# A change to a kernel

A Trainium2 kernel in Tile for eight cores. Each change is traced through the code before it is run; then its result is given, and at the end why.

## The inputs

From the reference program:

~~~python
D_MODEL = 1024
BATCH = 1
SEQ = 256
DEPTH = 2
HEAD_DIM = D_MODEL // 8
DILATED_CONFIGS = ((128, 1), (512, 4), (2048, 16))
N_GROUPS = len(DILATED_CONFIGS)
N_SLOT_HEADS = 4
N_ATTN_HEADS = N_GROUPS * N_SLOT_HEADS
QKV_WIDTH = 3 * N_ATTN_HEADS * HEAD_DIM
ATTN_WIDTH = N_SLOT_HEADS * HEAD_DIM
N_MEM = 256
N_MEM_HEADS = 4
MEM_WIDTH = N_MEM_HEADS * HEAD_DIM
N_FOURIER_GROUPS = 4
FOURIER_GROUP_DIM = HEAD_DIM
FOURIER_WIDTH = N_FOURIER_GROUPS * FOURIER_GROUP_DIM
MIX_WIDTH = ATTN_WIDTH + MEM_WIDTH
D_FF = ((8 * D_MODEL // 3 + 255) // 256) * 256
N_EXPERTS = 8
TOP_K = 2
D_FF_EXPERT = 7 * D_MODEL // 2
ALPHA = (2.0 * DEPTH) ** 0.25
BETA = (8.0 * DEPTH) ** -0.25
LN_EPS = 1e-5
NEG_INF = -1e30
N_EVEN = (DEPTH + 1) // 2
N_ODD = DEPTH // 2
kernel_name = "hybrid_dilated_fourier_memory_moe_encoder"
~~~

The reference program's inputs, by name, type and shape, before any split over the cores:

~~~text
x: bfloat16 [1, 256, 1024]
mem: bfloat16 [1, 256, 1024]
a_w_in: bfloat16 [1, 1024, 5120]
a_w_mem_kv: bfloat16 [1, 1024, 1024]
a_w_out: bfloat16 [1, 1024, 1024]
a_ln1_g: bfloat16 [1, 1024]
a_ln1_b: bfloat16 [1, 1024]
a_ffn_gate: bfloat16 [1, 1024, 2816]
a_ffn_up: bfloat16 [1, 1024, 2816]
a_ffn_down: bfloat16 [1, 2816, 1024]
a_ln2_g: bfloat16 [1, 1024]
a_ln2_b: bfloat16 [1, 1024]
b_w_in: bfloat16 [1, 1024, 1024]
b_fourier_g: bfloat16 [1, 4, 128]
b_w_mem_kv: bfloat16 [1, 1024, 1024]
b_w_out: bfloat16 [1, 1024, 1024]
b_ln1_g: bfloat16 [1, 1024]
b_ln1_b: bfloat16 [1, 1024]
b_router_w: bfloat16 [1, 1024, 8]
b_router_b: bfloat16 [1, 8]
b_moe_gate: bfloat16 [1, 8, 1024, 3584]
b_moe_up: bfloat16 [1, 8, 1024, 3584]
b_moe_down: bfloat16 [1, 8, 3584, 1024]
b_ln2_g: bfloat16 [1, 1024]
b_ln2_b: bfloat16 [1, 1024]
~~~

## The kernel

This version passes the check below. Parts that the changes do not touch are left out, as marked.

~~~python
import numpy as np
import concourse.bass as bass
from concourse import mybir
F32 = mybir.dt.float32
BF = mybir.dt.bfloat16
I32 = mybir.dt.int32
ALU = mybir.AluOpType
AF = mybir.ActivationFunctionType
AX = mybir.AxisListType
GROUPS = [list(range(8))]
ALL = ("core_a", "core_b", "hbm")
ALPHA = float(4.0 ** 0.25)
EPS = 1e-5
BIG = 1e34
def input_shard_spec():
    return {
        "a_ffn_gate": (None, None, ALL),
        "a_ffn_up": (None, None, ALL),
        "a_ffn_down": (None, ALL, None),
        "b_moe_gate": (None, ALL, None, None),
        "b_moe_up": (None, ALL, None, None),
        "b_moe_down": (None, ALL, None, None),
    }
def _bf16(a):
    import ml_dtypes
    return np.ascontiguousarray(a).astype(ml_dtypes.bfloat16)
def _constants():
    p = np.arange(128)
    ident = np.eye(128, dtype=np.float32)
# ... lines 30 to 71 left out
def kernel(tc, ins, outs):
    nc = tc.nc
    common_np, core_b_np, core_f_np = _constants()
    cst_common = nc.inline_tensor(common_np, name="cst_common")
    cst_core_b = nc.inline_tensor(core_b_np, name="cst_core_b")
    cst_core_f = nc.inline_tensor(core_f_np, name="cst_core_f")
    V, A, P, S, G = nc.vector, nc.scalar, nc.tensor, nc.sync, nc.gpsimd
    pid = nc.partition_id()
    ismem = nc.snap((pid + 2) // 8, min_val=0, max_val=1)
    par = nc.snap(pid % 2, min_val=0, max_val=1)
    grp = nc.snap(pid % 4, min_val=0, max_val=3)
    half = nc.snap(pid // 4, min_val=0, max_val=1)
    from contextlib import ExitStack
    with ExitStack() as es:
        keep = es.enter_context(tc.sbuf_pool(name="keep", bufs=1))
        psp = es.enter_context(tc.psum_pool(name="psp", bufs=4))
        def pbig():
            return psp.tile([128, 512], F32, tag="big", name="pbig")
        def ph():
            return psp.tile([128, 512], F32, tag="h", name="ph")
        def phb():
            return psp.tile([128, 1024], BF, tag="h", name="phb")
        cmn = keep.tile([128, 1154], BF, name="cmn")
        cb = keep.tile([128, 1024], BF, name="cb")
        cf = keep.tile([128, 152], F32, name="cf")
# ... lines 97 to 100 left out
        identf = cf[:, 24:152]
        BLK, XO = 24576, 6 * 24576 + 16384
        arena = es.enter_context(tc.sbuf_pool(name="arena", bufs=1))
        cur = {}
        def at(region, shape, dt, name):
            n = int(np.prod(shape[1:])) * (2 if dt == BF else 4)
            o = cur.get(region, region)
            cur[region] = o + (n + 31) // 32 * 32
            return arena.tile(shape, dt, name=name, offset=o)
        wg = [arena.tile([128, 8, 512], BF, name=f"wg{j}", offset=j * BLK) for j in range(4)]
        wu = [arena.tile([128, 8, 512], BF, name=f"wu{j}", offset=j * BLK + 8192) for j in range(4)]
        wd = [arena.tile([128, 4, 1024], BF, name=f"wd{j}", offset=j * BLK + 16384) for j in range(4)]
        R4, R5, R6, RX = 4 * BLK, 5 * BLK, 6 * BLK, XO + 8192
        gb = keep.tile([128, 72], F32, name="gb")
        ones = keep.tile([128, 128], F32, name="ones")
        V.memset(ones[:], 1.0 / 1024.0)
        epsc = keep.tile([128, 1], F32, name="epsc")
        V.memset(epsc[:], EPS)
        xres = keep.tile([128, 8, 32], F32, name="xres")
        k2T = keep.tile([128, 256], BF, name="k2T")
        v2 = keep.tile([128, 2, 128], BF, name="v2")
        w2in = at(XO, [128, 8, 256], BF, "w2in")
        w2out = at(XO, [128, 2, 1024], BF, "w2out")
        rw = keep.tile([128, 8, 8], BF, name="rw")
        rwf = keep.tile([128, 8, 8], F32, name="rwf")
        src = keep.tile([128, 8, 8, 32], BF, name="src")
        recv = keep.tile([128, 8, 256], BF, name="recv")
        every = keep.tile([128, 8, 256], BF, name="every")
        lgx = keep.tile([8, 8, 32], F32, name="lgx")
        lgs = keep.tile([8, 32], F32, name="lgs")
        pay = keep.tile([128, 256], BF, name="pay")
        zt = keep.tile([128, 8, 32], F32, name="zt")
        sq = keep.tile([128, 8, 32], F32, name="sq")
        st = keep.tile([128, 64], F32, name="st")
        ms = keep.tile([128, 64], F32, name="ms")
        tm = keep.tile([128, 64], F32, name="tm")
        def rsqrt(o, i):
            A.activation(out=o, in_=i, func=AF.Ln, bias=epsc[:, 0:1], scale=1.0)
            A.activation(out=o, in_=o, func=AF.Exp, scale=-0.5)
        def table(silu):
            A.preload_act_table_set("silu_and_others" if silu else "natural_log_exp_and_others")
        def a2a():
            with tc.collective(replica_groups=GROUPS, shared_outs=[recv[:]], sems=1) as cc:
                (sem,) = cc.sems
                inc = cc.remote_dma_broadcast_einops(
                    recv[:], src[:].rearrange("p s b t -> p s (b t)"), remote_sem=sem,
                    rearrange="R p S f -> S p R f")
                cc.wait_inc(sem, inc, acquire=[recv[:]])
        def ag(dst, s, pat="R p f -> S p R f"):
            with tc.collective(replica_groups=GROUPS, shared_outs=[dst], sems=1) as cc:
                (sem,) = cc.sems
                inc = cc.remote_dma_broadcast_einops(dst, s, remote_sem=sem, repeat=pat)
                cc.wait_inc(sem, inc, acquire=[dst])
        def agx(extra=False):
            dst = every[:].rearrange("p b (r t) -> p b r t", r=8)
            with tc.collective(replica_groups=GROUPS, shared_outs=[every[:], lgx[:]] if extra else [every[:]],
                               sems=2 if extra else 1) as cc:
                if extra:
                    inc2 = cc.remote_dma_broadcast_einops(lgx[:], lgs[:], remote_sem=cc.sems[1],
                                                          repeat="R p f -> S p R f")
                inc = cc.remote_dma_broadcast_einops(dst, pay[:, 0:256].rearrange("p (b t) -> p b t", b=8),
                                                     remote_sem=cc.sems[0], repeat="R p b t -> S p b R t")
                if extra:
                    cc.wait_inc(cc.sems[1], inc2, acquire=[lgx[:]])
                cc.wait_inc(cc.sems[0], inc, acquire=[every[:]])
        def layernorm(gi, bi, want_bf=True):
            ps = pbig()
            for r in range(8):
                P.matmul(ps[:, 0:256], lhsT=ident, rhs=recv[:, r, :], start=r == 0, stop=r == 7)
            zf = zt[:].rearrange("p b t -> p (b t)")
            V.scalar_tensor_tensor(out=zf, in0=xres[:].rearrange("p b t -> p (b t)"), scalar=ALPHA,
                                   in1=ps[:, 0:256], op0=ALU.mult, op1=ALU.add)
            A.activation(out=sq[:].rearrange("p b t -> p (b t)"), in_=zf, func=AF.Square)
            V.tensor_reduce(out=st[:, 0:32], in_=zt[:].rearrange("p b t -> p t b"), axis=AX.X, op=ALU.add)
            V.tensor_reduce(out=st[:, 32:64], in_=sq[:].rearrange("p b t -> p t b"), axis=AX.X, op=ALU.add)
            p2 = pbig()
            P.matmul(p2[:, 0:64], lhsT=ones[:], rhs=st[:], start=True, stop=True)
            V.tensor_copy(ms[:], p2[:, 0:64])
            V.tensor_tensor(out=tm[:, 0:32], in0=ms[:, 0:32], in1=ms[:, 0:32], op=ALU.mult)
            V.tensor_tensor(out=tm[:, 32:64], in0=ms[:, 32:64], in1=tm[:, 0:32], op=ALU.subtract)
            rsqrt(tm[:, 0:32], tm[:, 32:64])
            bc = lambda ap: ap.unsqueeze(1).to_broadcast([128, 8, 32])
            bg = lambda ap: ap.unsqueeze(2).to_broadcast([128, 8, 32])
            V.tensor_tensor(out=sq[:], in0=zt[:], in1=bc(ms[:, 0:32]), op=ALU.subtract)
            V.tensor_tensor(out=zt[:], in0=sq[:], in1=bc(tm[:, 0:32]), op=ALU.mult)
            V.tensor_tensor(out=sq[:], in0=zt[:], in1=bg(gb[:, gi * 8:gi * 8 + 8]), op=ALU.mult)
            if want_bf:
                V.tensor_tensor(out=pay[:, 0:256].rearrange("p (b t) -> p b t", b=8), in0=sq[:],
                                in1=bg(gb[:, bi * 8:bi * 8 + 8]), op=ALU.add)
            V.tensor_tensor(out=xres[:], in0=sq[:], in1=bg(gb[:, bi * 8:bi * 8 + 8]), op=ALU.add)
        def final():
            fin = arena.tile([32, 1024], BF, name="fin", offset=2 * BLK)
            for j in range(2):
                pt = ph()
                for i in range(4):
                    b = 4 * j + i
                    P.transpose(pt[0:32, i * 128:(i + 1) * 128], xres[:, b, :], identf)
                if j == 0:
                    V.tensor_copy(fin[:, 0:512], pt[0:32, :])
                else:
                    A.activation(out=fin[:, 512:1024], in_=pt[0:32, :], func=AF.Copy)
            allf = arena.tile([32, 8, 1024], BF, name="allf", offset=BLK)
            ag(allf[:], fin[:])
            S.dma_start(out=outs[0][0].rearrange("(r p) d -> p r d", p=32), in_=allf[:])
        def evac_y(j, ps):
            o = src[:, :, 2 * j:2 * j + 2, :].rearrange("p s b t -> p b s t")
            i = ps[:].rearrange("p (b s t) -> p b s t", b=2, s=8)
            if j % 2 == 0:
                V.tensor_copy(o, i)
            else:
                A.activation(out=o, in_=i, func=AF.Copy)
        if True:
            xr = at(R4, [128, 2, 1024], BF, "xr")
            mr = at(R4, [128, 2, 1024], BF, "mr")
# ... lines 215 to 217 left out
            wo = at(R5, [128, 2, 1024], BF, "wo")
            w2kv = at(R5, [128, 8, 256], BF, "w2kv")
            gr = at(R6, [72, 128], BF, "gr")
            V.memset(gr[:], 0.0)
            fg = at(R6, [128, 8, 352], BF, "fg")
            fu = at(R6, [128, 8, 352], BF, "fu")
            fd = at(RX, [128, 3, 1024], BF, "fd")
            table(False)
            S.dma_start(out=xr[:], in_=ins["x"][0].rearrange("(t p) d -> p t d", p=128))
            S.dma_start(out=cmn[:], in_=cst_common[:, :])
            win = ins["a_w_in"][0].rearrange("(c p) f -> p c f", p=128)
            wmk = ins["a_w_mem_kv"][0].rearrange("(c p) f -> p c f", p=128)
            S.dma_start(out=wq[:], in_=win[:, :, bass.ds(pid * 256 + ismem * 3072, 256)])
            S.dma_start(out=mr[:], in_=ins["mem"][0].rearrange("(t p) d -> p t d", p=128))
            S.dma_start(out=cf[:], in_=cst_core_f[bass.ds(pid, 1), :, :].rearrange("o p f -> (o p) f"))
            S.dma_start(out=wk[:], in_=win[:, :, bass.ds(pid * 256 + 1536, 256)], cond=pid < 6,
                        bounds_check="skip_entire_dma")
            S.dma_start(out=wk[:], in_=wmk[:, :, bass.ds(par * 256, 256)], cond=pid >= 6,
                        bounds_check="skip_entire_dma")
            S.dma_start(out=wv[:], in_=win[:, :, bass.ds(pid * 256 + 3072, 256)], cond=pid < 6,
                        bounds_check="skip_entire_dma")
            S.dma_start(out=wv[:], in_=wmk[:, :, bass.ds(par * 256 + 512, 256)], cond=pid >= 6,
                        bounds_check="skip_entire_dma")
            S.dma_start(out=cb[:], in_=cst_core_b[bass.ds(pid, 1), :, :].rearrange("o p f -> (o p) f"))
            S.dma_start(out=wo[:], in_=ins["a_w_out"][0, bass.ds(par * 256 + ismem * 512, 256), :].rearrange(
                "(c p) d -> p c d", p=128))
            for i, k in enumerate(("a_ln1_g", "a_ln1_b", "a_ln2_g", "a_ln2_b", "b_ln1_g", "b_ln1_b", "b_ln2_g",
                                   "b_ln2_b")):
                S.dma_start(out=gr[i * 8:(i + 1) * 8, :], in_=ins[k][0].rearrange("(b p) -> b p", p=128))
            S.dma_start(out=gr[64:65, 0:8], in_=ins["b_router_b"][:, :])
            S.dma_start(out=gr[65:66, :], in_=ins["b_fourier_g"][0, bass.ds(grp, 1), :])
            wkv = ins["b_w_mem_kv"][0].rearrange("(c p) f -> p c f", p=128)
            S.dma_start(out=w2kv[:, :, 0:128], in_=wkv[:, :, bass.ds(grp * 128, 128)])
            S.dma_start(out=w2kv[:, :, 128:256], in_=wkv[:, :, bass.ds(grp * 128 + 512, 128)])
            S.dma_start(out=fg[:], in_=ins["a_ffn_gate"][0].rearrange("(c p) f -> p c f", p=128))
            S.dma_start(out=fu[:], in_=ins["a_ffn_up"][0].rearrange("(c p) f -> p c f", p=128))
            S.dma_start(out=fd[:, 0:2, :], in_=ins["a_ffn_down"][0, 0:256, :].rearrange("(c p) d -> p c d", p=128))
            S.dma_start(out=fd[0:96, 2, :], in_=ins["a_ffn_down"][0, 256:352, :])
            w2i = ins["b_w_in"][0].rearrange("(c p) f -> p c f", p=128)
            S.dma_start(out=w2in[:, :, 0:128], in_=w2i[:, :, bass.ds(grp * 128, 128)])
            S.dma_start(out=w2in[:, :, 128:256], in_=w2i[:, :, bass.ds(grp * 128 + 512, 128)])
            S.dma_start(out=w2out[:, 0, :], in_=ins["b_w_out"][0, bass.ds(grp * 128, 128), :])
            S.dma_start(out=w2out[:, 1, :], in_=ins["b_w_out"][0, bass.ds(grp * 128 + 512, 128), :])
            S.dma_start(out=rw[:], in_=ins["b_router_w"][0].rearrange("(c p) e -> p c e", p=128))
            mg = ins["b_moe_gate"][0, 0].rearrange("(c p) f -> p c f", p=128)
            mu = ins["b_moe_up"][0, 0].rearrange("(c p) f -> p c f", p=128)
            md = ins["b_moe_down"][0, 0].rearrange("(c p) d -> p c d", p=128)
            def load_block(j):
                S.dma_start(out=wg[j][:], in_=mg[:, :, j * 512:(j + 1) * 512])
                S.dma_start(out=wu[j][:], in_=mu[:, :, j * 512:(j + 1) * 512])
                if j < 6:
                    S.dma_start(out=wd[j][:], in_=md[:, j * 4:(j + 1) * 4, :])
            for j in range(4):
                load_block(j)
            xmT = at(R5, [128, 2, 8, 256], BF, "xmT")
            for i, r in ((0, xr), (1, mr)):
                for t in range(2):
                    pt = phb()
                    for c in range(8):
                        P.transpose(pt[:, c * 128:(c + 1) * 128], r[:, t, c * 128:(c + 1) * 128], ident)
                    o = xmT[:, i, :, t * 128:(t + 1) * 128]
                    iv = pt[:].rearrange("p (c f) -> p c f", c=8)
                    if t == 0:
                        V.tensor_copy(o, iv)
                    else:
                        A.activation(out=o, in_=iv, func=AF.Copy)
# ... lines 284 to 310 left out
            for t in range(2):
                s_ = pbig()
                for h in range(2):
                    P.matmul(s_[:, h * 256:(h + 1) * 256], lhsT=qT[:, h, t * 128:(t + 1) * 128], rhs=kT[:, h, :],
                             start=True, stop=True)
                for h in range(2):
                    V.scalar_tensor_tensor(out=sc[:, t, h, :], in0=cb[:, t * 256:(t + 1) * 256], scalar=cf[:, h:h + 1],
                                           in1=s_[:, h * 256:(h + 1) * 256], op0=ALU.mult, op1=ALU.add)
                V.tensor_reduce(out=ml[:, t * 2:t * 2 + 2], in_=sc[:, t, :, :], axis=AX.X, op=ALU.max)
                V.tensor_scalar(out=nm[:, t * 2:t * 2 + 2], in0=ml[:, t * 2:t * 2 + 2], scalar1=-1.0, scalar2=None,
                                op0=ALU.mult)
                for h in range(2):
                    k = t * 2 + h
                    A.activation(out=pr[:, t, h, :], in_=sc[:, t, h, :], func=AF.Exp, bias=nm[:, k:k + 1], scale=1.0,
                                 accum_out=ml[:, 4 + k:5 + k])
            mlx = at(R6, [128, 8, 8], F32, "mlx")
            ag(mlx[:], ml[:])
            mm = at(R6, [128, 8, 4], F32, "mm")
            V.tensor_tensor(out=mm[:], in0=mlx[:, :, 0:4], in1=cf[:, 2:10].unsqueeze(2).to_broadcast([128, 8, 4]),
                            op=ALU.add)
            mx = at(R6, [128, 4], F32, "mx")
# ... lines 332 to 374 left out
            oT = at(R6, [128, 2, 256], BF, "oT")
            V.tensor_copy(oT[:].rearrange("p h q -> p (h q)"), pt[:, 0:512])
            for j in range(4):
                py = pbig()
                for i in range(2):
                    for h in range(2):
                        b = 2 * j + i
                        P.matmul(py[:, i * 256:(i + 1) * 256], lhsT=wo[:, h, b * 128:(b + 1) * 128], rhs=oT[:, h, :],
                                 start=h == 0, stop=h == 1)
                evac_y(j, py)
            a2a()
            pt = phb()
            P.transpose(pt[:, 0:72], gr[:], ident[0:72, 0:72])
            V.tensor_copy(gb[:], pt[:, 0:72])
            pk = pbig()
            for c in range(8):
                P.matmul(pk[:, 0:256], lhsT=w2kv[:, c, 0:128], rhs=xmT[:, 1, c, :], start=c == 0, stop=c == 7)
            A.activation(out=k2T[:], in_=pk[:, 0:256], func=AF.Copy)
            pv = pbig()
            for t in range(2):
                for c in range(8):
                    P.matmul(pv[:, t * 128:(t + 1) * 128], lhsT=xmT[:, 1, c, t * 128:(t + 1) * 128],
                             rhs=w2kv[:, c, 128:256], start=c == 0, stop=c == 7)
            A.activation(out=v2[:].rearrange("p t f -> p (t f)"), in_=pv[:, 0:256], func=AF.Copy)
            V.tensor_copy(rwf[:], rw[:])
            layernorm(0, 1)
            table(True)
            agx()
            hs = at(RX, [128, 3, 256], F32, "hs")
            ha = at(RX, [128, 3, 256], BF, "ha")
            for f in range(3):
                m = 128 if f < 2 else 96
                pg = ph()
                for w, o in ((fg, 0), (fu, 256)):
                    for c in range(8):
                        P.matmul(pg[0:m, o:o + 256], lhsT=w[:, c, f * 128:f * 128 + m],
# ... lines 411 to 413 left out
            for j in range(4):
                py = pbig()
                for i in range(2):
                    for f in range(3):
                        m = 128 if f < 2 else 96
                        b = 2 * j + i
                        P.matmul(py[:, i * 256:(i + 1) * 256], lhsT=fd[0:m, f, b * 128:(b + 1) * 128],
                                 rhs=ha[0:m, f, :], start=f == 0, stop=f == 2)
                evac_y(j, py)
            table(False)
            a2a()
            layernorm(2, 3)
            agx()
        cur[RX] = RX
        cur.pop(XO)
        if True:
            for j in (4, 5, 6):
                wg.append(arena.tile([128, 8, 512], BF, name=f"wg{j}", offset=j * BLK))
                wu.append(arena.tile([128, 8, 512], BF, name=f"wu{j}", offset=j * BLK + 8192))
                if j < 6:
                    wd.append(arena.tile([128, 4, 1024], BF, name=f"wd{j}", offset=j * BLK + 16384))
                load_block(j)
            pu = ph()
            for t in range(2):
                for c in range(8):
                    P.matmul(pu[:, t * 128:(t + 1) * 128], lhsT=every[:, c, t * 128:(t + 1) * 128],
                             rhs=w2in[:, c, 0:128], start=c == 0, stop=c == 7)
            pq = ph()
            for c in range(8):
                P.matmul(pq[:, 0:128], lhsT=w2in[:, c, 128:256],
                         rhs=every[:, c, bass.ds(half * 128, 128)], start=c == 0, stop=c == 7)
            un = at(RX, [128, 2, 128], BF, "un")
            for t in range(2):
# ... lines 447 to 488 left out
            for j in range(2):
                py = pbig()
                for i in range(4):
                    b = 4 * j + i
                    for k in range(2):
                        P.matmul(py[:, i * 128:(i + 1) * 128], lhsT=w2out[:, k, b * 128:(b + 1) * 128],
                                 rhs=mixT[:, k, :], start=k == 0, stop=k == 1)
                o = src[:, bass.ds(half * 4, 4), 4 * j:4 * j + 4, :].rearrange("p s b t -> p b s t")
                iv = py[:].rearrange("p (b s t) -> p b s t", b=4, s=4)
                if j == 0:
                    V.tensor_copy(o, iv)
                else:
                    A.activation(out=o, in_=iv, func=AF.Copy)
            a2a()
            layernorm(4, 5)
            plg = ph()
            for b in range(8):
                P.matmul(plg[0:8, 0:32], lhsT=rwf[:, b, :], rhs=xres[:, b, :], start=b == 0, stop=b == 7)
            V.tensor_scalar(out=lgs[:], in0=plg[0:8, 0:32], scalar1=gb[0:8, 64:65],
                            scalar2=None, op0=ALU.add)
            agx(True)
            lgT = at(RX, [8, 256], F32, "lgT")
            V.tensor_copy(lgT[:].rearrange("p (r t) -> p r t", r=8), lgx[:])
            pl = ph()
            for t in range(2):
                P.transpose(pl[:, t * 8:(t + 1) * 8], lgT[:, t * 128:(t + 1) * 128], identf[0:8, 0:8])
            lg = at(RX, [128, 2, 8], F32, "lg")
            V.tensor_copy(lg[:].rearrange("p t e -> p (t e)"), pl[:, 0:16])
            x3 = src[:].rearrange("p s b t -> p (s b t)").rearrange("p (t f) -> p t f", t=2)
            for t in range(2):
                pt = phb()
                for b in range(8):
                    P.transpose(pt[:, b * 128:(b + 1) * 128], every[:, b, t * 128:(t + 1) * 128], ident)
                if t == 0:
                    A.activation(out=x3[:, t, :], in_=pt[:], func=AF.Copy)
                else:
                    V.tensor_copy(x3[:, t, :], pt[:])
            mx8 = at(RX, [128, 2, 8], F32, "mx8")
            for t in range(2):
                V.max(out=mx8[:, t, :], in_=lg[:, t, :])
            el = at(RX, [128, 2, 8], F32, "el")
            V.tensor_tensor(out=el[:], in0=lg[:], in1=mx8[:, :, 0:1].to_broadcast([128, 2, 8]), op=ALU.subtract)
            A.activation(out=el[:].rearrange("p t e -> p (t e)"), in_=el[:].rearrange("p t e -> p (t e)"), func=AF.Exp)
            tk = at(RX, [128, 2, 8], F32, "tk")
            V.tensor_tensor(out=tk[:], in0=lg[:], in1=mx8[:, :, 1:2].to_broadcast([128, 2, 8]), op=ALU.is_ge)
            V.tensor_tensor(out=el[:], in0=el[:], in1=tk[:], op=ALU.mult)
            sm = at(RX, [128, 2], F32, "sm")
            V.tensor_reduce(out=sm[:], in_=el[:], axis=AX.X, op=ALU.add)
            V.reciprocal(sm[:], sm[:])
            ohb = cf[:, 10:18].unsqueeze(1).to_broadcast([128, 2, 8])
            V.tensor_tensor(out=el[:], in0=el[:], in1=ohb, op=ALU.mult)
            V.tensor_tensor(out=tk[:], in0=tk[:], in1=ohb, op=ALU.mult)
            table(True)
            we = at(RX, [128, 2], F32, "we")
            mk = at(RX, [128, 2], F32, "mk")
            V.tensor_reduce(out=we[:], in_=el[:], axis=AX.X, op=ALU.add)
# ... lines 545 to 550 left out
            V.tensor_copy(mb[:], mk[:].unsqueeze(2).to_broadcast([128, 2, 128]))
            A.activation(out=wb[:], in_=we[:].unsqueeze(2).to_broadcast([128, 2, 128]), func=AF.Copy)
            pp = ph()
            for t in range(2):
                P.matmul(pp[:, 0:257], lhsT=mb[:, t, :], rhs=cmn[:, 128 + t * 257:128 + (t + 1) * 257],
                         start=t == 0, stop=t == 1)
            pw = ph()
            for t in range(2):
                P.matmul(pw[:, t * 128:(t + 1) * 128], lhsT=wb[:, t, :], rhs=ident, start=True, stop=True)
            pc = ph()
            for t in range(2):
                for t2 in range(2):
                    P.matmul(pc[:, t:t + 1], lhsT=cmn[:, 128 + t2 * 257 + t * 128:128 + t2 * 257 + (t + 1) * 128],
                             rhs=mkb[:, t2:t2 + 1], start=t2 == 0, stop=t2 == 1)
            pos = at(RX, [128, 2], F32, "pos")
            V.tensor_copy(pos[:], pc[:, 0:2])
            ni = at(RX, [128, 1], I32, "ni")
            V.tensor_scalar(out=ni[:], in0=pp[:, 256:257], scalar1=1.0, scalar2=None, op0=ALU.max)
            wbs = at(RX, [128, 256], F32, "wbs")
            A.activation(out=wbs[:], in_=pw[:, 0:256], func=AF.Copy)
            sel = at(RX, [128, 2, 256], BF, "sel")
            for t in range(2):
                V.tensor_scalar(out=sel[:, t, :], in0=iota_f, scalar1=pos[:, t:t + 1], scalar2=mk[:, t:t + 1],
                                op0=ALU.is_equal, op1=ALU.mult)
            swT = at(RX, [128, 2, 256], BF, "swT")
# ... lines 576 to 579 left out
            for j in range(4):
# ... lines 581 to 587 left out
                if j % 2 == 0:
                    V.tensor_copy(o, px[:])
                else:
                    A.activation(out=o, in_=px[:], func=AF.Copy)
            nreg = P.value_load(ni[0:1, 0:1], min_val=1, max_val=256)
            shp = P.shape_register(0)
            P.move_shape([shp], [[(1, nreg)]])
            gp = [ph() for _ in range(2)]
            up = [ph() for _ in range(2)]
            yp = [pbig() for _ in range(4)]
            for t_ in gp + up + yp:
                V.memset(t_[:], 0.0)
            act = [at(XO, [128, 2, 256], BF, f"act{i}") for i in range(3)]
            sg = [at(RX, [128, 512], F32, f"sg{i}") for i in range(2)]
            shaped = lambda ap: ap.shape_from_register(shp)
            def down(f):
                w = wd[f // 4][:, f % 4, :]
                for b in range(8):
                    P.matmul(shaped(yp[b // 2][:, (b % 2) * 256:(b % 2) * 256 + 256]),
                             lhsT=w[:, b * 128:(b + 1) * 128], rhs=shaped(act[(f // 2) % 3][:, f % 2, :]),
                             start=f == 0 and b % 2 == 0, stop=f == 27, skip_group_check=True)
            for it in range(14):
                for w, pp_ in ((wg, gp[it % 2]), (wu, up[it % 2])):
# ... lines 611 to 618 left out
                if it == 2:
                    wd.append(arena.tile([128, 4, 1024], BF, name="wd6", offset=0))
                    S.dma_start(out=wd[6][:], in_=md[:, 24:28, :])
                if it > 0:
                    down(2 * it - 2)
                    down(2 * it - 1)
            down(26)
            down(27)
            yT = every
            table(False)
            for j in range(4):
                o = yT[:, 2 * j:2 * j + 2, :].rearrange("p b f -> p (b f)")
                if j % 2 == 0:
                    V.tensor_copy(o, yp[j][:])
                else:
                    A.activation(out=o, in_=yp[j][:], func=AF.Copy)
            yy = xe[:].rearrange("p b f -> p (b f)").rearrange("p (t f) -> p t f", t=2)
            for s in range(2):
                pt = phb()
                for b in range(8):
                    P.transpose(pt[:, b * 128:(b + 1) * 128], yT[:, b, s * 128:(s + 1) * 128], ident)
                if s == 0:
                    A.activation(out=yy[:, s, :], in_=pt[:], func=AF.Copy)
                else:
                    V.tensor_copy(yy[:, s, :], pt[:])
            for j in range(4):
                py = pbig()
                for i in range(2):
                    b = 2 * j + i
                    for s in range(2):
                        P.matmul(py[:, i * 256:(i + 1) * 256], lhsT=yy[:, s, b * 128:(b + 1) * 128], rhs=swT[:, s, :],
                                 start=s == 0, stop=s == 1)
                evac_y(j, py)
            a2a()
            layernorm(6, 7, want_bf=False)
            final()
~~~

## The check

Each version is built for the chip and then run in the instruction-level simulator with its race detector on. The run must end, and the outputs must be finite and agree with the reference within bounds. A version can fail by a data race, a semaphore race, a deadlock, NaN or inf, wrong values, a read of memory that it has not written, or a refusal by the build. The simulator fills memory that was never written with NaN and refuses most reads of bytes that still belong to an earlier tile. Tile gives a tile its slot at its first write; tiles of one tag take their slots in the order in which the code first writes them, while other ready work may be reordered; a deadlock over slots is found when the kernel is built. The race detector takes semaphore waits and drains, with what follows from them, as order. Queue order serves between TensorE's matmuls and transposes, except in the row-tile case below; on another engine it does not order a compute instruction's write after an earlier compute instruction's read, whatever the distance. It also counts as data races, when nothing orders them, two engines on one PSUM bank and 32-partition quadrant, reads included; two matmuls from different row tiles of one tiling mode into one bank and quadrant; and two Pool instructions in which different Q7 cores both read or both write the same 16 partitions, the cores being counted from each operand's start partition. A wait on an engine's compute instruction covers its earlier compute instructions. Most reads of SBUF or PSUM bytes last written under another tensor's name are refused, padding included.

## Change 1, to the kernel above

~~~diff
--- before.py
+++ after.py
@@ -83,6 +83,7 @@
     half = nc.snap(pid // 4, min_val=0, max_val=1)
     from contextlib import ExitStack
     with ExitStack() as es:
+        es.enter_context(tc.manual_schedule(engines={mybir.EngineType.SP, mybir.EngineType.Activation}))
         keep = es.enter_context(tc.sbuf_pool(name="keep", bufs=1))
         psp = es.enter_context(tc.psum_pool(name="psp", bufs=4))
         def pbig():
@@ -114,6 +115,8 @@
         gb = keep.tile([128, 72], F32, name="gb")
         ones = keep.tile([128, 128], F32, name="ones")
         V.memset(ones[:], 1.0 / 1024.0)
+        zeros = keep.tile([128, 128], BF, name="zeros")
+        V.memset(zeros[:], 0.0)
         epsc = keep.tile([128, 1], F32, name="epsc")
         V.memset(epsc[:], EPS)
         xres = keep.tile([128, 8, 32], F32, name="xres")
@@ -134,6 +137,13 @@
         st = keep.tile([128, 64], F32, name="st")
         ms = keep.tile([128, 64], F32, name="ms")
         tm = keep.tile([128, 64], F32, name="tm")
+        queue = []
+        def pump(n, after):
+            for _ in range(min(n, len(queue))):
+                for d in queue.pop(0)():
+                    if after is not None:
+                        tc.add_manual_dep(d.ins, after.ins.name, mybir.DependencyInfo(
+                            mybir.DependencyClass.Sync, mybir.DependencyReason.DATA), reason="pace")
         def rsqrt(o, i):
             A.activation(out=o, in_=i, func=AF.Ln, bias=epsc[:, 0:1], scale=1.0)
             A.activation(out=o, in_=o, func=AF.Exp, scale=-0.5)
@@ -184,10 +194,12 @@
             V.tensor_tensor(out=sq[:], in0=zt[:], in1=bc(ms[:, 0:32]), op=ALU.subtract)
             V.tensor_tensor(out=zt[:], in0=sq[:], in1=bc(tm[:, 0:32]), op=ALU.mult)
             V.tensor_tensor(out=sq[:], in0=zt[:], in1=bg(gb[:, gi * 8:gi * 8 + 8]), op=ALU.mult)
+            last = None
             if want_bf:
-                V.tensor_tensor(out=pay[:, 0:256].rearrange("p (b t) -> p b t", b=8), in0=sq[:],
+                last = V.tensor_tensor(out=pay[:, 0:256].rearrange("p (b t) -> p b t", b=8), in0=sq[:],
                                 in1=bg(gb[:, bi * 8:bi * 8 + 8]), op=ALU.add)
             V.tensor_tensor(out=xres[:], in0=sq[:], in1=bg(gb[:, bi * 8:bi * 8 + 8]), op=ALU.add)
+            return last
         def final():
             fin = arena.tile([32, 1024], BF, name="fin", offset=2 * BLK)
             for j in range(2):
@@ -206,9 +218,8 @@
             o = src[:, :, 2 * j:2 * j + 2, :].rearrange("p s b t -> p b s t")
             i = ps[:].rearrange("p (b s t) -> p b s t", b=2, s=8)
             if j % 2 == 0:
-                V.tensor_copy(o, i)
-            else:
-                A.activation(out=o, in_=i, func=AF.Copy)
+                return V.tensor_copy(o, i)
+            return A.activation(out=o, in_=i, func=AF.Copy)
         if True:
             xr = at(R4, [128, 2, 1024], BF, "xr")
             mr = at(R4, [128, 2, 1024], BF, "mr")
@@ -223,52 +234,67 @@
             fu = at(R6, [128, 8, 352], BF, "fu")
             fd = at(RX, [128, 3, 1024], BF, "fd")
             table(False)
+            win = ins["a_w_in"][0].rearrange("(c p) f -> p c f", p=128)
+            wmk = ins["a_w_mem_kv"][0].rearrange("(c p) f -> p c f", p=128)
             S.dma_start(out=xr[:], in_=ins["x"][0].rearrange("(t p) d -> p t d", p=128))
             S.dma_start(out=cmn[:], in_=cst_common[:, :])
-            win = ins["a_w_in"][0].rearrange("(c p) f -> p c f", p=128)
-            wmk = ins["a_w_mem_kv"][0].rearrange("(c p) f -> p c f", p=128)
             S.dma_start(out=wq[:], in_=win[:, :, bass.ds(pid * 256 + ismem * 3072, 256)])
             S.dma_start(out=mr[:], in_=ins["mem"][0].rearrange("(t p) d -> p t d", p=128))
-            S.dma_start(out=cf[:], in_=cst_core_f[bass.ds(pid, 1), :, :].rearrange("o p f -> (o p) f"))
             S.dma_start(out=wk[:], in_=win[:, :, bass.ds(pid * 256 + 1536, 256)], cond=pid < 6,
                         bounds_check="skip_entire_dma")
             S.dma_start(out=wk[:], in_=wmk[:, :, bass.ds(par * 256, 256)], cond=pid >= 6,
                         bounds_check="skip_entire_dma")
+            S.dma_start(out=cf[:], in_=cst_core_f[bass.ds(pid, 1), :, :].rearrange("o p f -> (o p) f"))
+            S.dma_start(out=cb[:], in_=cst_core_b[bass.ds(pid, 1), :, :].rearrange("o p f -> (o p) f"))
             S.dma_start(out=wv[:], in_=win[:, :, bass.ds(pid * 256 + 3072, 256)], cond=pid < 6,
                         bounds_check="skip_entire_dma")
             S.dma_start(out=wv[:], in_=wmk[:, :, bass.ds(par * 256 + 512, 256)], cond=pid >= 6,
                         bounds_check="skip_entire_dma")
-            S.dma_start(out=cb[:], in_=cst_core_b[bass.ds(pid, 1), :, :].rearrange("o p f -> (o p) f"))
             S.dma_start(out=wo[:], in_=ins["a_w_out"][0, bass.ds(par * 256 + ismem * 512, 256), :].rearrange(
                 "(c p) d -> p c d", p=128))
-            for i, k in enumerate(("a_ln1_g", "a_ln1_b", "a_ln2_g", "a_ln2_b", "b_ln1_g", "b_ln1_b", "b_ln2_g",
-                                   "b_ln2_b")):
-                S.dma_start(out=gr[i * 8:(i + 1) * 8, :], in_=ins[k][0].rearrange("(b p) -> b p", p=128))
-            S.dma_start(out=gr[64:65, 0:8], in_=ins["b_router_b"][:, :])
-            S.dma_start(out=gr[65:66, :], in_=ins["b_fourier_g"][0, bass.ds(grp, 1), :])
-            wkv = ins["b_w_mem_kv"][0].rearrange("(c p) f -> p c f", p=128)
-            S.dma_start(out=w2kv[:, :, 0:128], in_=wkv[:, :, bass.ds(grp * 128, 128)])
-            S.dma_start(out=w2kv[:, :, 128:256], in_=wkv[:, :, bass.ds(grp * 128 + 512, 128)])
-            S.dma_start(out=fg[:], in_=ins["a_ffn_gate"][0].rearrange("(c p) f -> p c f", p=128))
-            S.dma_start(out=fu[:], in_=ins["a_ffn_up"][0].rearrange("(c p) f -> p c f", p=128))
-            S.dma_start(out=fd[:, 0:2, :], in_=ins["a_ffn_down"][0, 0:256, :].rearrange("(c p) d -> p c d", p=128))
-            S.dma_start(out=fd[0:96, 2, :], in_=ins["a_ffn_down"][0, 256:352, :])
-            w2i = ins["b_w_in"][0].rearrange("(c p) f -> p c f", p=128)
-            S.dma_start(out=w2in[:, :, 0:128], in_=w2i[:, :, bass.ds(grp * 128, 128)])
-            S.dma_start(out=w2in[:, :, 128:256], in_=w2i[:, :, bass.ds(grp * 128 + 512, 128)])
-            S.dma_start(out=w2out[:, 0, :], in_=ins["b_w_out"][0, bass.ds(grp * 128, 128), :])
-            S.dma_start(out=w2out[:, 1, :], in_=ins["b_w_out"][0, bass.ds(grp * 128 + 512, 128), :])
-            S.dma_start(out=rw[:], in_=ins["b_router_w"][0].rearrange("(c p) e -> p c e", p=128))
             mg = ins["b_moe_gate"][0, 0].rearrange("(c p) f -> p c f", p=128)
             mu = ins["b_moe_up"][0, 0].rearrange("(c p) f -> p c f", p=128)
             md = ins["b_moe_down"][0, 0].rearrange("(c p) d -> p c d", p=128)
-            def load_block(j):
-                S.dma_start(out=wg[j][:], in_=mg[:, :, j * 512:(j + 1) * 512])
-                S.dma_start(out=wu[j][:], in_=mu[:, :, j * 512:(j + 1) * 512])
+            wkv = ins["b_w_mem_kv"][0].rearrange("(c p) f -> p c f", p=128)
+            w2i = ins["b_w_in"][0].rearrange("(c p) f -> p c f", p=128)
+            def dma(out, in_):
+                return lambda: [S.dma_start(out=out, in_=in_)]
+            def vectors():
+                r = []
+                for i, k in enumerate(("a_ln1_g", "a_ln1_b", "a_ln2_g", "a_ln2_b", "b_ln1_g", "b_ln1_b", "b_ln2_g",
+                                       "b_ln2_b")):
+                    r.append(S.dma_start(out=gr[i * 8:(i + 1) * 8, :], in_=ins[k][0].rearrange("(b p) -> b p", p=128)))
+                r.append(S.dma_start(out=gr[64:65, 0:8], in_=ins["b_router_b"][:, :]))
+                r.append(S.dma_start(out=gr[65:66, :], in_=ins["b_fourier_g"][0, bass.ds(grp, 1), :]))
+                return r
+            def pair(t, w, lo):
+                return lambda: [S.dma_start(out=t[:, :, i * 128:(i + 1) * 128],
+                                            in_=w[:, :, bass.ds(grp * 128 + i * 512, 128)]) for i in lo]
+            def w2o():
+                return [S.dma_start(out=w2out[:, i, :], in_=ins["b_w_out"][0, bass.ds(grp * 128 + i * 512, 128), :])
+                        for i in range(2)]
+            queue += [vectors,
+                     dma(fg[:], ins["a_ffn_gate"][0].rearrange("(c p) f -> p c f", p=128)),
+                     dma(fu[:], ins["a_ffn_up"][0].rearrange("(c p) f -> p c f", p=128)),
+                     pair(w2kv, wkv, (0,)), pair(w2kv, wkv, (1,)),
+                     dma(fd[:, 0:2, :], ins["a_ffn_down"][0, 0:256, :].rearrange("(c p) d -> p c d", p=128)),
+                     dma(fd[0:96, 2, :], ins["a_ffn_down"][0, 256:352, :]),
+                     pair(w2in, w2i, (0,)), pair(w2in, w2i, (1,)), w2o,
+                     dma(rw[:], ins["b_router_w"][0].rearrange("(c p) e -> p c e", p=128))]
+            def block(j):
+                if j == 4:
+                    for i in (4, 5, 6):
+                        wg.append(arena.tile([128, 8, 512], BF, name=f"wg{i}", offset=i * BLK))
+                        wu.append(arena.tile([128, 8, 512], BF, name=f"wu{i}", offset=i * BLK + 8192))
+                        if i < 6:
+                            wd.append(arena.tile([128, 4, 1024], BF, name=f"wd{i}", offset=i * BLK + 16384))
+                q = [lambda: dma(wg[j][:], mg[:, :, j * 512:(j + 1) * 512])(),
+                     lambda: dma(wu[j][:], mu[:, :, j * 512:(j + 1) * 512])()]
                 if j < 6:
-                    S.dma_start(out=wd[j][:], in_=md[:, j * 4:(j + 1) * 4, :])
+                    q.append(lambda: dma(wd[j][:], md[:, j * 4:(j + 1) * 4, :])())
+                return q
             for j in range(4):
-                load_block(j)
+                queue += block(j)
             xmT = at(R5, [128, 2, 8, 256], BF, "xmT")
             for i, r in ((0, xr), (1, mr)):
                 for t in range(2):
@@ -321,9 +347,10 @@
                                 op0=ALU.mult)
                 for h in range(2):
                     k = t * 2 + h
-                    A.activation(out=pr[:, t, h, :], in_=sc[:, t, h, :], func=AF.Exp, bias=nm[:, k:k + 1], scale=1.0,
+                    last = A.activation(out=pr[:, t, h, :], in_=sc[:, t, h, :], func=AF.Exp, bias=nm[:, k:k + 1], scale=1.0,
                                  accum_out=ml[:, 4 + k:5 + k])
             mlx = at(R6, [128, 8, 8], F32, "mlx")
+            pump(3, last)
             ag(mlx[:], ml[:])
             mm = at(R6, [128, 8, 4], F32, "mm")
             V.tensor_tensor(out=mm[:], in0=mlx[:, :, 0:4], in1=cf[:, 2:10].unsqueeze(2).to_broadcast([128, 8, 4]),
@@ -381,24 +408,15 @@
                         b = 2 * j + i
                         P.matmul(py[:, i * 256:(i + 1) * 256], lhsT=wo[:, h, b * 128:(b + 1) * 128], rhs=oT[:, h, :],
                                  start=h == 0, stop=h == 1)
-                evac_y(j, py)
+                last = evac_y(j, py)
+            pump(4, last)
             a2a()
             pt = phb()
             P.transpose(pt[:, 0:72], gr[:], ident[0:72, 0:72])
             V.tensor_copy(gb[:], pt[:, 0:72])
-            pk = pbig()
-            for c in range(8):
-                P.matmul(pk[:, 0:256], lhsT=w2kv[:, c, 0:128], rhs=xmT[:, 1, c, :], start=c == 0, stop=c == 7)
-            A.activation(out=k2T[:], in_=pk[:, 0:256], func=AF.Copy)
-            pv = pbig()
-            for t in range(2):
-                for c in range(8):
-                    P.matmul(pv[:, t * 128:(t + 1) * 128], lhsT=xmT[:, 1, c, t * 128:(t + 1) * 128],
-                             rhs=w2kv[:, c, 128:256], start=c == 0, stop=c == 7)
-            A.activation(out=v2[:].rearrange("p t f -> p (t f)"), in_=pv[:, 0:256], func=AF.Copy)
-            V.tensor_copy(rwf[:], rw[:])
-            layernorm(0, 1)
+            last = layernorm(0, 1)
             table(True)
+            pump(7, last)
             agx()
             hs = at(RX, [128, 3, 256], F32, "hs")
             ha = at(RX, [128, 3, 256], BF, "ha")
@@ -419,20 +437,29 @@
                         b = 2 * j + i
                         P.matmul(py[:, i * 256:(i + 1) * 256], lhsT=fd[0:m, f, b * 128:(b + 1) * 128],
                                  rhs=ha[0:m, f, :], start=f == 0, stop=f == 2)
-                evac_y(j, py)
+                last = evac_y(j, py)
             table(False)
+            pump(2, last)
             a2a()
-            layernorm(2, 3)
+            pk = pbig()
+            for c in range(8):
+                P.matmul(pk[:, 0:256], lhsT=w2kv[:, c, 0:128], rhs=xmT[:, 1, c, :], start=c == 0, stop=c == 7)
+            A.activation(out=k2T[:], in_=pk[:, 0:256], func=AF.Copy)
+            pv = pbig()
+            for t in range(2):
+                for c in range(8):
+                    P.matmul(pv[:, t * 128:(t + 1) * 128], lhsT=xmT[:, 1, c, t * 128:(t + 1) * 128],
+                             rhs=w2kv[:, c, 128:256], start=c == 0, stop=c == 7)
+            A.activation(out=v2[:].rearrange("p t f -> p (t f)"), in_=pv[:, 0:256], func=AF.Copy)
+            V.tensor_copy(rwf[:], rw[:])
+            last = layernorm(2, 3)
+            pump(4, last)
             agx()
         cur[RX] = RX
         cur.pop(XO)
         if True:
             for j in (4, 5, 6):
-                wg.append(arena.tile([128, 8, 512], BF, name=f"wg{j}", offset=j * BLK))
-                wu.append(arena.tile([128, 8, 512], BF, name=f"wu{j}", offset=j * BLK + 8192))
-                if j < 6:
-                    wd.append(arena.tile([128, 4, 1024], BF, name=f"wd{j}", offset=j * BLK + 16384))
-                load_block(j)
+                queue += block(j)
             pu = ph()
             for t in range(2):
                 for c in range(8):
@@ -498,25 +525,26 @@
                 if j == 0:
                     V.tensor_copy(o, iv)
                 else:
-                    A.activation(out=o, in_=iv, func=AF.Copy)
+                    last = A.activation(out=o, in_=iv, func=AF.Copy)
+            pump(3, last)
             a2a()
-            layernorm(4, 5)
-            plg = ph()
+            last = layernorm(4, 5)
+            pump(99, last)
+            psm = ph()
             for b in range(8):
-                P.matmul(plg[0:8, 0:32], lhsT=rwf[:, b, :], rhs=xres[:, b, :], start=b == 0, stop=b == 7)
-            V.tensor_scalar(out=lgs[:], in0=plg[0:8, 0:32], scalar1=gb[0:8, 64:65],
+                P.matmul(psm[0:8, 32:64], lhsT=rwf[:, b, :], rhs=xres[:, b, :], start=b == 0, stop=b == 7)
+            V.tensor_scalar(out=lgs[:], in0=psm[0:8, 32:64], scalar1=gb[0:8, 64:65],
                             scalar2=None, op0=ALU.add)
             agx(True)
             lgT = at(RX, [8, 256], F32, "lgT")
             V.tensor_copy(lgT[:].rearrange("p (r t) -> p r t", r=8), lgx[:])
-            pl = ph()
-            for t in range(2):
-                P.transpose(pl[:, t * 8:(t + 1) * 8], lgT[:, t * 128:(t + 1) * 128], identf[0:8, 0:8])
+            for t in range(2):
+                P.transpose(psm[:, t * 8:(t + 1) * 8], lgT[:, t * 128:(t + 1) * 128], identf[0:8, 0:8])
             lg = at(RX, [128, 2, 8], F32, "lg")
-            V.tensor_copy(lg[:].rearrange("p t e -> p (t e)"), pl[:, 0:16])
+            V.tensor_copy(lg[:].rearrange("p t e -> p (t e)"), psm[:, 0:16])
             x3 = src[:].rearrange("p s b t -> p (s b t)").rearrange("p (t f) -> p t f", t=2)
             for t in range(2):
-                pt = phb()
+                pt = psp.tile([128, 1024], BF, tag="big", name="pt")
                 for b in range(8):
                     P.transpose(pt[:, b * 128:(b + 1) * 128], every[:, b, t * 128:(t + 1) * 128], ident)
                 if t == 0:
@@ -538,7 +566,6 @@
             ohb = cf[:, 10:18].unsqueeze(1).to_broadcast([128, 2, 8])
             V.tensor_tensor(out=el[:], in0=el[:], in1=ohb, op=ALU.mult)
             V.tensor_tensor(out=tk[:], in0=tk[:], in1=ohb, op=ALU.mult)
-            table(True)
             we = at(RX, [128, 2], F32, "we")
             mk = at(RX, [128, 2], F32, "mk")
             V.tensor_reduce(out=we[:], in_=el[:], axis=AX.X, op=ALU.add)
@@ -557,13 +584,12 @@
             pw = ph()
             for t in range(2):
                 P.matmul(pw[:, t * 128:(t + 1) * 128], lhsT=wb[:, t, :], rhs=ident, start=True, stop=True)
-            pc = ph()
             for t in range(2):
                 for t2 in range(2):
-                    P.matmul(pc[:, t:t + 1], lhsT=cmn[:, 128 + t2 * 257 + t * 128:128 + t2 * 257 + (t + 1) * 128],
+                    P.matmul(psm[:, 64 + t:65 + t], lhsT=cmn[:, 128 + t2 * 257 + t * 128:128 + t2 * 257 + (t + 1) * 128],
                              rhs=mkb[:, t2:t2 + 1], start=t2 == 0, stop=t2 == 1)
             pos = at(RX, [128, 2], F32, "pos")
-            V.tensor_copy(pos[:], pc[:, 0:2])
+            V.tensor_copy(pos[:], psm[:, 64:66])
             ni = at(RX, [128, 1], I32, "ni")
             V.tensor_scalar(out=ni[:], in0=pp[:, 256:257], scalar1=1.0, scalar2=None, op0=ALU.max)
             wbs = at(RX, [128, 256], F32, "wbs")
@@ -592,11 +618,18 @@
             nreg = P.value_load(ni[0:1, 0:1], min_val=1, max_val=256)
             shp = P.shape_register(0)
             P.move_shape([shp], [[(1, nreg)]])
-            gp = [ph() for _ in range(2)]
-            up = [ph() for _ in range(2)]
+            gp, up = [], []
+            for i in range(2):
+                gp.append(ph())
+                up.append(ph())
             yp = [pbig() for _ in range(4)]
-            for t_ in gp + up + yp:
+            for t_ in (gp[0], up[0]):
+                P.matmul(t_[:], lhsT=zeros[:], rhs=cmn[:, 0:512], start=True, stop=True)
+            for t_ in (gp[1], up[1]):
+                A.activation(out=t_[:], in_=cmn[:, 0:512], func=AF.Copy, scale=0.0)
+            for t_ in yp:
                 V.memset(t_[:], 0.0)
+            table(True)
             act = [at(XO, [128, 2, 256], BF, f"act{i}") for i in range(3)]
             sg = [at(RX, [128, 512], F32, f"sg{i}") for i in range(2)]
             shaped = lambda ap: ap.shape_from_register(shp)
@@ -625,7 +658,6 @@
             down(26)
             down(27)
             yT = every
-            table(False)
             for j in range(4):
                 o = yT[:, 2 * j:2 * j + 2, :].rearrange("p b f -> p (b f)")
                 if j % 2 == 0:
@@ -648,7 +680,8 @@
                     for s in range(2):
                         P.matmul(py[:, i * 256:(i + 1) * 256], lhsT=yy[:, s, b * 128:(b + 1) * 128], rhs=swT[:, s, :],
                                  start=s == 0, stop=s == 1)
-                evac_y(j, py)
+                last = evac_y(j, py)
+            table(False)
             a2a()
             layernorm(6, 7, want_bf=False)
             final()
~~~

### Trace

1. Hunks in order.
 - `tc.manual_schedule` fixes SP and Activation in code order.
 - `zeros` [128,128] BF in `keep` adds 256 B per partition.
 - `queue`/`pump` add paced DMAs with manual edges.
 - `layernorm` and `evac_y` return an instruction.
 - The input DMAs are reordered. The `gr`, `fg`, `fu`, `w2kv`, `fd`, `w2in`, `w2out`, `rw` and block 0 to 3 loads become queue entries.
 - Pumps of 3, 4, 7, 2, 4, 3 and 99 appear. The k2T/v2/rwf work moves past the second `a2a`.
 - Blocks 4 to 6 are queued.
 - `psm` (tag h) replaces `plg`, `pl` and `pc`; the x3 `pt` moves to tag big.
 - `gp`/`up` are interleaved and zeroed by TensorE and ScalarE.
 - Three `table` calls move.

2. Does each queued load come before its first reader? The first list has 11 entries: vectors, fg, fu, w2kv0, w2kv1, fd01, fd2, w2in0, w2in1, w2out, rw. Blocks 0 to 3 add 12, making 23.
 - `pump(3)`: vectors, fg, fu.
 - `pump(4)`: both w2kv halves and both fd parts.
 - `pump(7)`: w2in0, w2in1, w2out, rw, wg0, wu0, wd0.
 - `pump(2)`: wg1, wu1. The next `pump(4)`: wd1, wg2, wu2, wd2.
 - Then 3 of block 3 are left, and `queue += block(j)` adds 3+3+2=8. `pump(3)` takes wg3, wu3, wd3, and `pump(99)` takes the 8.
 
 Readers: `P.transpose(pt[:, 0:72], gr[:]` follows the first pump; the FFN reads of fg, fu and fd follow the second; the moved `pk` and `V.tensor_copy(rwf[:], rw[:])` follow the second and third; `pu` reads w2in after the third. Every queued MoE load is emitted before the expert loop. All writes precede their reads in code, so Tile draws the data edges.

3. Do the lambdas bind the right block? In `block(j)`, `j` is a parameter, so each call has its own cell. Calling `block(4)` appends wg/wu for 4, 5, 6 and wd for 4, 5, so `wg[5]` exists when the entry runs. `wd[6]` is still appended at `it == 2`, making index 6. The indices agree.

4. Can the manual edge form a cycle? `tc.add_manual_dep(d.ins, after.ins.name, ...)` names the new DMA first and an already emitted instruction second. Read as the DMA waiting for `after`, each edge points back in code: the last Exp for the first pump, `evac_y`'s ScalarE copy for the second, the `pay` write for the third. None of these needs a DMA later in code. SP in code order therefore waits only for work preceding it, and nothing printed makes an earlier instruction need a later SP one.

5. Arena reuse: `wg[4]` starts at R4 over xr and mr, `wg[5]` at R5 over wo, w2kv and xmT, `wg[6]` at R6 over gr, fg and fu. The moved `pk`/`pv` read xmT and w2kv later than before. Could block 5 overwrite them first? Its DMAs are emitted only at `pump(99, last)`, after `layernorm(4, 5)`, while `pk`/`pv` stand before `layernorm(2, 3)`. The new tile's first write must wait for the old tiles' readers. wu6 ends at R6+16384 = XO, so it does not reach w2in or act. The order of the `at()` calls is unchanged, so offsets are too; left-out tiles there are not judged.

6. Space: the growth is 256 B, and the arena's RX total includes left-out tiles, so no sum can be formed.

7. Tag h around `psm`: live at once are `psm` (until `V.tensor_copy(pos[:], psm[:, 64:66])`), `pp` and `pw`. That is 3 of 4 slots. x3's `pt` no longer takes tag h. `gp`/`up` then need all four, and their code follows the last reads of `psm`, `pp` and `pw`. The first writes come gp0, up0 (TensorE), gp1, up1 (ScalarE), each wanting a slot whose readers stand earlier. The px lines are partly left out, but their printed evacuations precede the `gp` zeroing. Tag big holds two x3 `pt` tiles, evacuated before `yp` takes its four. No fifth live tile appears.

8. Three uses share the `psm` bank: columns 32:64 (8 matmuls, partitions 0:8), 0:16 (transposes), 64:66 (`pc`). Does a later start destroy an earlier result? The Trainium skill's PSUM page states that `first_mm` clears written bits over the bank's quadrants and leaves data. Each group is closed and its values read before the next: lgs reads 32:64, and `agx(True)` carries lgs into lgx, lgT and the transposes. `lg` copies 0:16; `mx8` and `tk` follow from it, and the later column writes take `mkb`. The lines making `mkb` from the mask are left out. Even without that link, Tile's bank tracking orders the VectorE read against the TensorE write. Column 64's pair finishes (t2=0 start, t2=1 stop) before column 65 starts, so no open sum is lost.

9. Zeroing gp0/up0: lhsT `zeros` is BF, rhs `cmn[:, 0:512]` is BF, output 512 fp32 = 2 KiB, one bank. `zeros` is memset whole and cmn is DMA-loaded whole; `_constants` is partly left out, but the passing code uses these columns as identity and masks. The product is 0 provided they are finite. The written bits are now set; would the experts' sums be altered? The loop's flags are left out, yet gp[0] is reused at it=2, 4 and onward, so its sum must restart there; a set bit over zero adds nothing in any case.

10. gp1/up1: `A.activation(out=t_[:], in_=cmn[:, 0:512], func=AF.Copy, scale=0.0)` reads SBUF and writes fp32 PSUM, which ScalarE may do. It gives 0 for finite cmn. What if columns past nreg held other finite numbers? `down` takes `rhs=shaped(act...)`, so only nreg columns enter yp, and yp's other columns come from `V.memset(t_[:], 0.0)`. Finite leftovers would stay out of the result.

11. Tables: Activation runs in code order. `table(True)` now stands after the zeroing and before the loop; between the Exp on `el` and that point the printed ScalarE work is Copy. The deleted `table(False)` is replaced by one before the last `a2a`; yT, yy and `evac_y` are Copy, and Ln/Exp come in `layernorm(6, 7)` afterwards. Cheap functions such as copy are in every set, per the Trainium skill's ScalarE page. The order suits each function.

12. `pump` uses `last`: in the two-step w2out loop, j=1 assigns it from ScalarE; `layernorm` returns the `pay` instruction wherever its result is pumped; `layernorm(6, 7)` returns None unused. No undefined name.

13. x3's `pt` is [128,1024] BF, 2 KiB, with unit-step 128-column transposes of BF `every`: aligned pairs, one bank. Both evacuations into src follow the earlier `a2a` that reads src.

14. No fault follows from the printed lines. The riskiest new access is the delayed read of xmT and w2kv beside block 5, closed by block 5's DMAs being emitted at `pump(99, last)` after those reads. Next is the shared `psm` bank, closed by the read-before-next-write chain. Residual risk sits in the manual scheduling's handling by the builder. The change is expected to pass.

Verdict before the run: it passes the check (chance of passing: 80 in 100).

### Result

The version passed the check.

## Why change 1 passed

A near version read memory that it had not written, or went out of bounds:

~~~text
concourse.bass_interp.WorkerFailure: Worker process crashed during simulation: 1 (exit code 1), 3 (exit code 1), 4 (exit code 1), 5 (exit code 1), 6 (exit code 1), 7 (exit code 1), 8 (exit code 1)
Worker 1 raised RuntimeError: Attempt to read data for sbuf tensor rw_211 (id: 29) accessed memory that's uninitialized
(The other workers' errors are in this exception's `raised`, and on stderr.)
~~~

From that version to this one (the hunks that bear on the fault; 4 others are left out):

~~~diff
--- before.py
+++ after.py
@@ -413,15 +415,4 @@
             P.transpose(pt[:, 0:72], gr[:], ident[0:72, 0:72])
             V.tensor_copy(gb[:], pt[:, 0:72])
-            pk = pbig()
-            for c in range(8):
-                P.matmul(pk[:, 0:256], lhsT=w2kv[:, c, 0:128], rhs=xmT[:, 1, c, :], start=c == 0, stop=c == 7)
-            A.activation(out=k2T[:], in_=pk[:, 0:256], func=AF.Copy)
-            pv = pbig()
-            for t in range(2):
-                for c in range(8):
-                    P.matmul(pv[:, t * 128:(t + 1) * 128], lhsT=xmT[:, 1, c, t * 128:(t + 1) * 128],
-                             rhs=w2kv[:, c, 128:256], start=c == 0, stop=c == 7)
-            A.activation(out=v2[:].rearrange("p t f -> p (t f)"), in_=pv[:, 0:256], func=AF.Copy)
-            V.tensor_copy(rwf[:], rw[:])
             last = layernorm(0, 1)
             table(True)
@@ -451,4 +442,15 @@
             pump(2, last)
             a2a()
+            pk = pbig()
+            for c in range(8):
+                P.matmul(pk[:, 0:256], lhsT=w2kv[:, c, 0:128], rhs=xmT[:, 1, c, :], start=c == 0, stop=c == 7)
+            A.activation(out=k2T[:], in_=pk[:, 0:256], func=AF.Copy)
+            pv = pbig()
+            for t in range(2):
+                for c in range(8):
+                    P.matmul(pv[:, t * 128:(t + 1) * 128], lhsT=xmT[:, 1, c, t * 128:(t + 1) * 128],
+                             rhs=w2kv[:, c, 128:256], start=c == 0, stop=c == 7)
+            A.activation(out=v2[:].rearrange("p t f -> p (t f)"), in_=pv[:, 0:256], func=AF.Copy)
+            V.tensor_copy(rwf[:], rw[:])
             last = layernorm(2, 3)
             pump(4, last)
~~~

The easiest break was a queued load being emitted after its first reader. Tile builds its edges from accesses in the order the code makes them, so a DMA still in `queue` gives an earlier reader nothing to wait for. `rw` is the 11th entry: `pump(3, last)` and `pump(4, last)` emit entries 1 to 7, and `pump(7, last)` emits 8 to 14, which include `rw`.

In the near version `V.tensor_copy(rwf[:], rw[:])` stood before `last = layernorm(0, 1)`, when only seven entries were out. No write of `rw` preceded it, and the message says so: "sbuf tensor rw_211 ... accessed memory that's uninitialized". The neighbouring `pk` and `pv` were safe even there, since both w2kv halves are entries 4 and 5.

In the passing version the copy stands after the second `a2a()`, past `pump(7, last)`, so the `rw` load comes first and a read-after-write edge orders the two. The first use of `rwf`, the router matmul after `layernorm(4, 5)`, is later still. The rule comes from the code and Tile's dependency tracking; the message confirms the broken order. The remaining queued loads also precede their printed readers.

The trace in hindsight. Step 2 decided it: it counts the entries per pump, puts `rw` in `pump(7)` and places the rwf copy after it. Step 14 names xmT beside block 5 as the riskiest access, but the near version broke at `rw`.

Step 1 miscounts in "Three `table` calls move": the diff moves two, one `table(True)` and one `table(False)`.

Step 5 is false in "wg[5] at R5 over wo, w2kv and xmT": wg[5] spans 8192 bytes, wo and w2kv take 4096 each, and xmT is allocated after them, so it starts at R5+8192 or later, outside wg[5]. The closure by `pump(99, last)` stands.

Steps 7, 8 and 9 touch left-out lines (px, `mkb`, the expert loop's flags). The pass settles the open doubts on slots, the manual edges and the set written bits; the chip is not run.

To carry over. When loads move into a queue emitted by counted pumps, count the entries up to each first reader and check that the load is emitted before that reader in code, since Tile orders a read only after writes already traced.
